# A change to a kernel

A Trainium2 kernel in raw Bass for eight cores. Each change is traced through the code before it is run; then its result is given, and at the end why.

## The inputs

From the reference program:

~~~python
D_MODEL = 2048
BATCH = 8
SEQ = 2048
DEPTH = 1
HEAD_DIM = 64
BLOCK = 128
SWA_WINDOW = 128
SWA_Q_HEADS = (D_MODEL // 2) // HEAD_DIM
SWA_KV_HEADS = max(1, SWA_Q_HEADS // 8)
SWA_GROUP = SWA_Q_HEADS // SWA_KV_HEADS
DIFF_V_DIM = 2 * HEAD_DIM
DIFF_HEADS = (D_MODEL // 2) // DIFF_V_DIM
D_FF = -(-(8 * D_MODEL) // (3 * 256)) * 256
PLE_DIM = 256
EPS = 1e-6
W_SWA_Q = SWA_Q_HEADS * HEAD_DIM
W_SWA_KV = SWA_KV_HEADS * HEAD_DIM
W_DIFF_QK = DIFF_HEADS * 2 * HEAD_DIM
W_DIFF_V = DIFF_HEADS * DIFF_V_DIM
IN_WIDTH = W_SWA_Q + 2 * W_SWA_KV + 2 * W_DIFF_QK + W_DIFF_V
SPLITS = tuple(int(c) for c in np.cumsum([W_SWA_Q, W_SWA_KV, W_SWA_KV, W_DIFF_QK, W_DIFF_QK]))
MIX_WIDTH = W_SWA_Q + W_DIFF_V
kernel_name = "hybrid_swa_sink_diff_attn_block"
def setup_inputs(seed: int = 0) -> dict:
    key = jax.random.key(seed)
    ks = jax.random.split(key, 24)
    f32 = jnp.float32
    def w(k, shape, fan_in):
        return jax.random.normal(k, shape, f32) * (fan_in ** -0.5)
    def gain(k, shape):
        return 1.0 + 0.01 * jax.random.normal(k, shape, f32)
    return {
        "x": jax.random.normal(ks[0], (BATCH, SEQ, D_MODEL), f32),
        "p": jax.random.normal(ks[1], (DEPTH, BATCH, SEQ, PLE_DIM), f32),
        "g_attn": gain(ks[2], (DEPTH, D_MODEL)),
        "w_in": w(ks[3], (DEPTH, D_MODEL, IN_WIDTH), D_MODEL),
        "qn_swa": gain(ks[4], (DEPTH, HEAD_DIM)),
        "kn_swa": gain(ks[5], (DEPTH, HEAD_DIM)),
        "sinks": jax.random.normal(ks[6], (DEPTH, SWA_Q_HEADS), f32),
        "qn_diff": gain(ks[7], (DEPTH, HEAD_DIM)),
        "kn_diff": gain(ks[8], (DEPTH, HEAD_DIM)),
        "lambda_q1": 0.1 * jax.random.normal(ks[9], (DEPTH, HEAD_DIM), f32),
        "lambda_k1": 0.1 * jax.random.normal(ks[10], (DEPTH, HEAD_DIM), f32),
        "lambda_q2": 0.1 * jax.random.normal(ks[11], (DEPTH, HEAD_DIM), f32),
        "lambda_k2": 0.1 * jax.random.normal(ks[12], (DEPTH, HEAD_DIM), f32),
        "g_sub": gain(ks[13], (DEPTH, DIFF_V_DIM)),
        "w_out": w(ks[14], (DEPTH, MIX_WIDTH, D_MODEL), MIX_WIDTH),
        "g_ffn": gain(ks[15], (DEPTH, D_MODEL)),
        "w_gate": w(ks[16], (DEPTH, D_MODEL, D_FF), D_MODEL),
        "w_up": w(ks[17], (DEPTH, D_MODEL, D_FF), D_MODEL),
        "w_down": w(ks[18], (DEPTH, D_FF, D_MODEL), D_FF),
        "g_ple": gain(ks[19], (DEPTH, D_MODEL)),
        "w_ple_gate": w(ks[20], (DEPTH, D_MODEL, D_MODEL), D_MODEL),
        "w_ple_proj": w(ks[21], (DEPTH, PLE_DIM, D_MODEL), PLE_DIM),
        "g_ple_out": gain(ks[22], (DEPTH, D_MODEL)),
    }
~~~

## The kernel

This version passes the check below. Parts that the changes do not touch are left out, as marked.

~~~python
import numpy as np
from contextlib import ExitStack
import concourse.bass as bass
import concourse.mybir as mybir
from concourse.bass_utils import run_bass_kernel_spmd
F32 = mybir.dt.float32
BF16 = mybir.dt.bfloat16
ALU = mybir.AluOpType
AF = mybir.ActivationFunctionType
AX = mybir.AxisListType
S = 2048
D = 2048
HT = S // 2
DFF = 5632
NF = DFF // 128
EPS = 1e-6
NEG = -30000.0
C_GATTN, C_GFFN, C_GPLE, C_GPO = 0, 16, 32, 48
C_QNS, C_KNS, C_QND, C_KND, C_GSUB = 64, 65, 66, 67, 68
C_SINK = 69
C_LQ1, C_LK1, C_LQ2, C_LK2 = 77, 141, 205, 269
C_SROW = 333
C_GSROW = 349
NCST = 480
class Once:
    def __init__(self, eng):
        self.eng = eng
        self.seen = {}
    def wait_ge(self, sem, v):
        if v > self.seen.get(sem.name, 0):
            self.eng.wait_ge(sem, v)
            self.seen[sem.name] = v
class Plan:
    def __init__(self):
        self.steps = []
        self.qk = []
        self.vc = []
        self.clk = 0.0
        self.soon = []
        self.busy = False
        self.ring = 0
        self.fil = []
        self.credit = 0.0
        self.nbank = 0
        self.banks = [7, 3, 4, 5, 6]
        self.nsc = 0
        self.nev = 0
        self.ntp = 0
        self.nod = 0
        self.build()
    def step(self, *s):
        self.steps.append(s)
    def spend(self, ns):
        self.clk += ns
        self.settle()
    def settle(self, force=False):
        if self.busy:
            return
        self.busy = True
        while self.soon:
            i = min(range(len(self.soon)), key=lambda a: self.soon[a][0])
            if self.soon[i][0] > self.clk and not force:
                break
            self.soon.pop(i)[1]()
        self.busy = False
    def later(self, ns, fn):
        self.soon.append((self.clk + ns, fn))
    def rbank(self):
        b = self.ring % 3
        self.ring += 1
        return b
    def pbank(self):
        b = self.banks[self.nbank % len(self.banks)]
        self.nbank += 1
        return b
    def fill(self, ns):
        self.credit += ns
        while self.fil and self.credit > 0:
            t0 = self.clk
            c, fn = self.fil.pop(0)
            fn()
            self.spend(c)
            self.credit -= self.clk - t0
    def fill_all(self):
        self.credit = 0.0
        while self.fil:
            c, fn = self.fil.pop(0)
            fn()
            self.spend(c)
    def fill_cost(self):
        return sum(c for c, _ in self.fil) * 1.1
    def qk_chunk(self, wi, c0, tc, dst):
        me = {}
        wait_ss = 4300 if wi < 8 else 3400
        def mm(k):
            if k == 0:
                me['ch'] = len(self.qk)
                self.qk.append((wi, c0, tc, self.pbank(), dst))
            self.step('mm', me['ch'], k)
            if k == 15:
                self.step('square', me['ch'])
                self.later(800, split)
        def split():
            self.step('split', me['ch'])
            self.later(wait_ss, ss)
        def ss():
            self.step('ss', me['ch'], self.rbank())
            self.clk += 432
            self.later(900, lambda: self.step('fin', me['ch']))
        return [(216, lambda k=k: mm(k)) for k in range(16)]
    def v_chunk(self, wi, c0, ncol, tb0, dst):
        me = {}
        nt = 512 // ncol
        def mm(i, k):
            if i == 0 and k == 0:
                me['vc'] = len(self.vc)
                self.vc.append((wi, c0, ncol, tb0, self.pbank(), dst))
            self.step('vm', me['vc'], i, k)
            if i == nt - 1 and k == 15:
                self.step('vout', me['vc'])
        return [(ncol * 0.43, lambda i=i, k=k: mm(i, k)) for i in range(nt) for k in range(16)]
    def wload(self, wi):
        return [(0, lambda: self.step('wload', wi))] if wi < 17 else []
    def head_qk(self, h, wi):
        out = []
        for tc in range(4):
            out += self.qk_chunk(wi, 0, tc, ('dq', h))
            out += self.qk_chunk(wi, 128, tc, ('dk', h))
        return out + self.wload(wi + 3)
    def pair_v(self, pr, wi, half):
        out = []
        for j in range(half * 4, half * 4 + 4):
            out += self.v_chunk(wi, 0, 256, j * 2, ('dv', pr, j))
        return out + (self.wload(wi + 3) if half == 1 else [])
    def head_zero(self, s, then):
        for i in range(4):
            self.later(300 + 4500 * i, lambda i=i: self.step('zero', s, i))
        self.later(300 + 4500 * 4, then)
    def build(self):
        for pc in range(4):
            self.step('stat', 0, pc)
            if pc == 0:
                self.step('wload', 0)
        self.step('wload', 1)
        self.step('statfin', 0, self.rbank())
        for k in range(16):
            self.step('norm', 0, k)
        self.step('wload', 2)
        for tc in range(4):
            jobs = [self.qk_chunk(0, 0, tc, ('sk', 0)), self.v_chunk(0, 128, 128, tc * 4, ('sv', tc))]
            for qi in range(4):
                jobs.append(self.qk_chunk(1 + qi // 2, (qi % 2) * 128, tc, ('sq', 0, qi)))
            if tc < 3:
                for pc, dl in enumerate((0, 1500, 5000, 8000)):
                    self.later(dl, lambda pc=pc, tc=tc: self.step('stat', tc + 1, pc))
                self.later(11500, lambda tc=tc: self.step('statfin', tc + 1, self.rbank()))
                for k in range(16):
                    self.later(12500 + 600 * k, lambda k=k, tc=tc: self.step('norm', tc + 1, k))
            if tc == 3:
                self.step('table')
            for ji, jb in enumerate(jobs):
                for c, fn in jb:
                    fn()
                    self.spend(c)
                if tc == 3 and ji in (1, 3, 5):
                    self.step('wload', 3 + ji // 2)
        self.nbank = 0
        self.banks = [3, 4, 5]
        for wi in (3, 4):
            for cc in range(2):
                for tc in range(4):
                    self.fil += self.qk_chunk(wi, cc * 128, tc, ('sq', 1, (wi - 3) * 2 + cc))
            self.fil += self.wload(wi + 3)
        self.local_group(0)
        self.step('ones', 0)
        self.head_zero(0, lambda: self.step('aug', 0))
        self.fil += self.pair_v(0, 5, 0) + self.pair_v(0, 5, 1) + self.head_qk(0, 6)
        self.local_group(1)
        vw = {1: 7, 2: 10, 3: 13}
        qw = [5, 8, 9, 11, 12, 14, 15, 16]
        for h in range(7):
            if h == 0:
                self.head_zero(1, lambda: self.step('aug', 1))
            else:
                self.step('aug', h + 1)
            if h < 6:
                pr = h // 2 + 1
                if h % 2 == 0:
                    self.step('ones', pr)
                self.fil += self.pair_v(pr, vw[pr], h % 2)
            self.fil += self.head_qk(h + 1, qw[h + 1])
            if h == 6:
                self.step('gramload')
            self.diff_head(h)
        self.fil += self.gram()
        self.diff_head(7)
        self.ring = 0
        self.tail = len(self.steps)
        self.rbank = lambda: 6
        self.settle(True)
    def local_group(self, g):
        ratio = self.fill_cost() / (31 * 2 * (216 + 112) + 16 * 240)
        q = []
        def front(n, par, kb):
            i = self.nsc
            self.nsc += 1
            self.step('lscore', i, g, n, par, kb, self.rbank())
            self.spend(216)
            self.fill(ratio * 216)
            return i
        def back(n, par, kb, i):
            self.step('lval', i, g, n, par, kb)
            self.spend(112)
            self.fill(ratio * 112)
            if kb == n:
                self.step('lout', i, g, n, par)
                if par == 1:
                    self.later(3000, lambda: tpose(n))
        def tpose(n):
            self.step('ltp', g, n, self.rbank())
            self.clk += 240
        for n in range(16):
            for par in range(2):
                for kb in ((n - 1, n) if n > 0 else (n,)):
                    q.append((n, par, kb, front(n, par, kb)))
                    if len(q) > 3:
                        back(*q.pop(0))
        while q:
            back(*q.pop(0))
        self.fill_all()
    def diff_head(self, h):
        bnd = 1600.0
        attn = 2 * sum((512 - max(0, j - 4 * c) * 128) * 0.84 for c in range(4) for j in range(4 * c + 4))
        ratio = max(0.0, (self.fill_cost() - 8 * bnd) / attn)
        q = []
        def front(c, m, j):
            n = 512 - max(0, j - 4 * c) * 128
            i = self.nsc
            self.nsc += 1
            self.step('score', i, h, c, m, j, self.rbank())
            self.spend(n * 0.42)
            self.fill(ratio * n * 0.42)
            return i
        def back(c, m, j, i):
            if j == 0:
                self.fill(bnd)
            self.step('val', i, h, c, m, j)
            n = 512 - max(0, j - 4 * c) * 128
            self.spend(n * 0.42)
            self.fill(ratio * n * 0.42)
            if j == 4 * c + 3:
                self.step('out', i, h, c, m)
                if m == 1:
                    self.later(4000, lambda: fin1(c))
        def fin1(c):
            self.step('orstd', h, c)
            self.later(1200, lambda: fin2(c))
        def fin2(c):
            self.step('onorm', h, c)
            self.later(3500, lambda: fin3(c))
        def fin3(c):
            self.step('tp', h, c, self.rbank())
            self.clk += 240
        for c in range(4):
            self.step('hook', h, c)
            for m in range(2):
                for j in range(4 * c + 4):
                    q.append((c, m, j, front(c, m, j)))
                    if len(q) > 3:
                        back(*q.pop(0))
        while q:
            back(*q.pop(0))
        self.fill_all()
    def gram(self):
        out = [(4000, lambda: None), (4500, lambda: None)]
        for m in range(2):
            for k in range(16):
                out.append((110, lambda m=m, k=k: self.step('gmm', m, k)))
        out.append((0, lambda: self.step('gout')))
        out.append((1500, lambda: None))
        for tc in range(4):
            for mt in range(2):
                for i in range(4):
                    out.append((216, lambda tc=tc, mt=mt, i=i: self.step('pmm', tc, mt, i)))
                out.append((1500, lambda tc=tc, mt=mt: self.step('pout', tc, mt)))
        return out
def build_nc():
    nc = bass.Bass("TRN2", target_bir_lowering=False)
    dt_in = lambda n, s, d=F32: nc.dram_tensor(n, s, d, kind="ExternalInput").ap()
    xT = dt_in("xT", [D, S])
    pT = dt_in("pT", [256, S])
    w_in = dt_in("w_in", [17, 128, 16, 256])
    w_out = dt_in("w_out", [8, 128, 16, 256])
    w_gate = dt_in("w_gate", [NF // 2, 128, 16, 256])
    w_up = dt_in("w_up", [NF // 2, 128, 16, 256])
    w_down = dt_in("w_down", [16, 128, NF, 128])
    w_pg = dt_in("w_pg", [8, 128, 16, 256])
    w_pp = dt_in("w_pp", [256, D])
    w_ppT = dt_in("w_ppT", [128, 16, 256])
    cstd = dt_in("cst", [128, NCST])
    tb_swa = dt_in("tb_swa", [128, 4096])
    aug = dt_in("aug", [48, S])
    tb_c = dt_in("tb_c", [128, 256])
    outT = nc.dram_tensor("outT", [D, S], F32, kind="ExternalOutput").ap()
    hbuf = nc.dram_tensor("hbuf", [D, S], F32, kind="Internal").ap()
    ybuf = nc.dram_tensor("ybuf", [D, S], BF16, kind="Internal").ap()
    r3buf = nc.dram_tensor("r3buf", [128, S], F32, kind="Internal").ap()
    r1buf = nc.dram_tensor("r1buf", [128, HT], F32, kind="Internal").ap()
    accbuf = nc.dram_tensor("accbuf", [128, HT], F32, kind="Internal").ap()
    vbuf = nc.dram_tensor("vbuf", [D, S], BF16, kind="Internal").ap()
    xv = xT.rearrange("(kc p) s -> p kc s", p=128)
    yv = ybuf.rearrange("(kc p) s -> p kc s", p=128)
    vbv = vbuf.rearrange("(kc p) s -> p kc s", p=128)
    aug_v = aug.rearrange("(h a r) s -> h a r s", h=8, a=2, r=3)
    tbl_v = tb_swa.rearrange("p (a b) -> p a b", a=8, b=512)
    w_pp_v = w_pp.rearrange("(kc p) n -> p kc n", p=128)
    pT_v = pT.rearrange("(kc p) s -> p kc s", p=128)
    plan = Plan()
    front, tail = plan.steps[:plan.tail], plan.steps[plan.tail:]
    QK, VC = plan.qk, plan.vc
    nqk = len(QK)
    ch_of = {(c[4], c[2]): i for i, c in enumerate(QK)}
    vc_of = {c[5]: i for i, c in enumerate(VC)}
    last_of_w = {}
    for st_ in plan.steps:
        if st_[0] == 'mm':
            last_of_w[QK[st_[1]][0]] = ('qk', st_[1])
        if st_[0] == 'vm':
            last_of_w[VC[st_[1]][0]] = ('v', st_[1])
    sc_end = {}
    for st_ in plan.steps:
        if st_[0] == 'score':
            sc_end[st_[2]] = st_[1]
    DVE_CASTS = min(i for i, c in enumerate(QK) if c[0] >= 8)
    ARENA_B = 204 * 1024
    with ExitStack() as st:
        T = lambda name, shape, dt: st.enter_context(nc.sbuf_tensor(name, shape, dt))
        sem = lambda name: st.enter_context(nc.semaphore(name))
        sems = lambda name, n: [sem("%s%d" % (name, i)) for i in range(n)]
        arena = T("arena", [128, ARENA_B // 2], BF16)
        cst = T("cstt", [128, NCST], F32)
        drv = T("drv", [128, 32], F32)
        ones_f = T("ones_f", [128, 128], F32)
        blk_b = T("blk_b", [128, 128], BF16)
        cb = T("cb", [128, 256], BF16)
        est = T("est", [128, 16], F32)
        sm = T("sm", [128, 64], F32)
        psall = st.enter_context(nc.psum_tensor("psall", [128, 4096], F32))
        ps = [psall[:, i * 512:(i + 1) * 512] for i in range(8)]
        psb = [a.bitcast(BF16) for a in ps]
        def at(kb, shape, dt):
            esz = 2 if dt == BF16 else 4
            n = int(np.prod(shape[1:]))
            off = int(kb * 1024)
            assert off + n * esz <= ARENA_B
            v = arena[:, off // 2:(off + n * esz) // 2]
            if dt != BF16:
                v = v.bitcast(dt)
            if len(shape) == 3:
                v = v.rearrange("p (a b) -> p a b", a=shape[1], b=shape[2])
            return v
        xpc = [at(142 + 8 * i, [128, 4, 512], F32) for i in range(6)]
        uT = at(0, [128, 16, S], BF16)
        wB = [at(64 + 8 * i, [128, 16, 256], BF16) for i in range(3)]
        uq = [at(88 + 16 * i, [128, 4, S], BF16) for i in range(2)]
        kg = [[at(120 + 8 * g + 4 * m, [128, S], BF16) for m in range(2)] for g in range(2)]
        vag = [at(136 + 3 * g, [128, 16, 66], BF16) for g in range(2)]
        tbl = at(152, [128, 8, 512], F32)
        yst = [at(168 + 4 * i, [128, 4, 512], BF16) for i in range(2)]
        ebuf = [at(176 + i, [128, 512], BF16) for i in range(6)]
        ta = [at(182 + 2 * i, [128, 512], F32) for i in range(3)]
        yk = [at(188 + i, [128, 512], BF16) for i in range(2)]
        sqn = [at(190 + 2 * i, [128, 512], F32) for i in range(2)]
        hi = [at(194 + i, [128, 512], BF16) for i in range(2)]
        lo = [at(196 + i, [128, 512], BF16) for i in range(2)]
        rt = [at(198 + 2 * i, [128, 512], F32) for i in range(3)]
        dq = [[at(88 + 16 * s_ + 4 * m, [128, S], BF16) for m in range(2)] for s_ in range(2)]
        dk = [[at(96 + 16 * s_ + 4 * m, [128, S], BF16) for m in range(2)] for s_ in range(2)]
        vd = [at(o, [128, 16, 130], BF16) for o in (142, 147, 120, 125)]
        atb = [at(o, [128, 4, 128], F32) for o in (130, 132)]
        od = [at(o, [128, 4, 128], F32) for o in (134, 168)]
        sqd = at(170, [128, 4, 128], F32)
        ytk = [at(o, [128, 4, 128], BF16) for o in (172, 173)]
        ys = [at(o, [128, 512], BF16) for o in (174, 175, 182)]
        acc_e = at(104, [128, 512], F32)
        acc_o = at(106, [128, 512], F32)
        sqx = [at(108 + 2 * i, [128, 512], F32) for i in range(4)]
        rtx = at(116, [128, 512], F32)
        lam_t = at(118, [128, 128], F32)
        pT_g = at(160, [128, 2, S], BF16)
        wpT = at(152, [128, 16, 256], BF16)
        ghi = at(88, [128, 2, 256], BF16)
        glo = at(89, [128, 2, 256], BF16)
        ptmp = at(184, [128, 512], F32)
        pss = [at(144 + 2 * i, [128, 512], F32) for i in range(4)]
        rstd3 = at(174, [128, S], F32)
        yT = at(0, [128, 16, S], BF16)
        wC = [at(64 + 8 * i, [128, 16, 256], BF16) for i in range(2)]
        ht = [at(80, [128, HT], F32), at(84, [128, HT], F32), at(144, [128, HT], F32)]
        xc = [at(o, [128, HT], F32) for o in (136, 140, 186, 190)]
        sqC = at(148, [128, HT], F32)
        rall = at(196, [128, S], F32)
        uF = at(88, [128, 16, HT], BF16)
        uc = [at(8 * i, [128, 8, 512], BF16) for i in range(7)]
        U11, U22, U1, U2, U5, U6, U7 = uc
        aT = at(56, [128, NF, HT], BF16)
        raw = [at(156 + 8 * i, [128, 16, 256], BF16) for i in range(3)]
        ext = [at(144 + 6 * i, [128, 24, 128], BF16) for i in range(2)]
        wd = [at(o, [128, 22, 128], BF16) for o in (144, 172, 150)]
        sil_at = lambda o: [at(o + 2 * i, [128, 512], F32) for i in range(4)]
        upt_at = lambda o: [at(o + 8 + 2 * i, [128, 512], F32) for i in range(2)]
        snap_at = lambda o: [[at(o + 12 + 6 * s_ + 2 * i, [128, 512], F32) for i in range(3)] for s_ in range(2)]
        bufs = [(sil_at(o), upt_at(o), snap_at(o)) for o in (180, 112)]
        hr = [[[at(120 + 8 * s_ + 4 * i, [128, HT], F32) for i in range(2)] for s_ in range(2)],
              [[at(156 + 4 * i, [128, HT], F32) for i in range(2)]] * 2]
        utmp = [[[at(136 + 2 * s_ + i, [128, 512], BF16) for i in range(2)] for s_ in range(2)],
                [[at(164 + 2 * s_ + i, [128, 512], BF16) for i in range(2)] for s_ in range(2)]]
        rs1 = at(168, [128, HT], F32)
        h1 = [at(180 + 4 * i, [128, HT], F32) for i in range(3)]
        us = [at(192 + 2 * i, [128, HT], BF16) for i in range(2)]
        sqE = at(196, [128, HT], F32)
        acc2 = at(200, [128, HT], F32)
        uP = [at(o, [128, 16, HT], BF16) for o in (0, 100)]
        wpp = at(40, [128, 2, D], BF16)
        pTb = at(48, [128, 2, S], BF16)
        wp = [at(o, [128, 16, 256], BF16) for o in (32, 56, 64, 72)]
        r3 = at(156, [128, S], F32)
        r2 = [at(164, [128, HT], F32), acc2]
        h3 = [at(80 + 4 * i, [128, HT], F32) for i in range(5)]
        o3 = [at(o, [128, HT], F32) for o in (132, 136, 140, 184)]
        sg = [at(144 + 2 * i, [128, 512], F32) for i in range(4)]
        tt = [at(172 + 2 * i, [128, 512], F32) for i in range(4)]
        maskb = cb[:, 0:128]
        ident = cb[:, 128:256]
        g_of = {'sk': cst[:, C_KNS:C_KNS + 1], 'sq': drv[:, 0:1], 'dq': drv[:, 1:2], 'dk': cst[:, C_KND:C_KND + 1]}
        gsr = cst[:, C_GSROW:C_GSROW + 128]
        gs_bc = bass.AP(gsr.tensor, gsr.offset, [list(gsr.ap[0]), [0, 4], [1, 128]])
        smc = lambda i: sm[:, i * 4:i * 4 + 4]
        def wide(ap, n):
            return bass.AP(ap.tensor, ap.offset, [list(ap.ap[0]), [1, 4], [0, n]])
        def O_of(h, m):
            b0 = (6, 4)[m] if h == 7 else 6
            return psall[:, b0 * 512:(b0 + 2) * 512].rearrange("p (a b) -> p a b", a=4, b=256), b0
        order = [(nb * 4 + n2, hf) for nb in range(4) for hf in (0, 1) for n2 in range(4)]
        H1C = [6, 5, 5]
        HTC = [11, 11, 10]
        NSTD = 3
        NBLK = NF
        RC = [15, 15, 14]
        WC = [11, 11, 10]
# ... lines 451 to 488 left out
        def tensor(pe):
# ... lines 490 to 493 left out
            def steps(todo):
                nonlocal nst, nev
                for p in todo:
                    kind = p[0]
                    if kind == 'statfin':
# ... lines 499 to 501 left out
                        w.wait_ge(s_acce, tc * 7 + 7)
                        pe.matmul(ps[b], lhsT=ones_f[:], rhs=acc_e, start=True, stop=False)
                        w.wait_ge(s_acco, tc * 7 + 7)
                        pe.matmul(ps[b], lhsT=ones_f[:], rhs=acc_o, start=False, stop=True).then_inc(s_stat, 1)
                        free[b] = (s_xln, tc + 1)
                    elif kind == 'mm':
                        ch, k = p[1], p[2]
                        wi, c0, tc, b, dst = QK[ch]
                        if k == 0:
                            w.wait_ge(*free[b])
                            w.wait_ge(d_wB[wi % 3], 16 * (wi // 3 + 1))
                        w.wait_ge(s_norm, tc * 16 + k + 1)
                        mm = pe.matmul(ps[b], lhsT=wB[wi % 3][:, k, c0:c0 + 128], rhs=uT[:, k, tc * 512:tc * 512 + 512],
                                       start=k == 0, stop=k == 15)
                        if k == 15:
                            mm.then_inc(s_mm, 1)
                            free[b] = (s_fin, ch + 1)
                    elif kind == 'ss':
                        ch, b = p[1], p[2]
                        w.wait_ge(*free[b])
                        w.wait_ge(*lo_done(ch))
                        pe.matmul(ps[b], lhsT=blk_b[:], rhs=hi[ch % 2], start=True, stop=False)
                        pe.matmul(ps[b], lhsT=blk_b[:], rhs=lo[ch % 2], start=False, stop=True).then_inc(s_ss, 1)
                        free[b] = (s_ln, ch + 1)
                    elif kind == 'vm':
                        vc, i, k = p[1], p[2], p[3]
                        wi, c0, ncol, tb0, b, dst = VC[vc]
                        if i == 0 and k == 0:
                            w.wait_ge(*free[b])
# ... lines 531 to 533 left out
                        mm = pe.matmul(ps[b][:, i * ncol:(i + 1) * ncol], lhsT=uT[:, k, t * 128:t * 128 + 128],
                                       rhs=wB[wi % 3][:, k, c0:c0 + ncol], start=k == 0, stop=k == 15)
                        if i == 512 // ncol - 1 and k == 15:
                            mm.then_inc(s_vm, 1)
                            free[b] = (s_vout, vc + 1)
                    elif kind == 'lscore':
# ... lines 540 to 544 left out
                        pe.matmul(ps[b], lhsT=kg[g][par][:, kb * 128:kb * 128 + 128], rhs=uq[g][:, :, n * 128:n * 128 + 128],
                                  start=True, stop=True).then_inc(s_sc, 1)
                        free[b] = (s_add, i + 1)
                    elif kind == 'lval':
# ... lines 549 to 555 left out
                        for q in range(4):
                            mm = pe.matmul(ps[ob][:, q * 128:q * 128 + 65], lhsT=ebuf[i % 6][:, q * 128:q * 128 + 128],
                                           rhs=vag[g][:, kb, 0:65], start=q == 0 and kb == max(n - 1, 0), stop=kb == n,
                                           skip_group_check=True)
                        mm.then_inc(s_val, 1)
                        if kb == n:
# ... lines 562 to 572 left out
                    elif kind == 'score':
                        i, h, c, m, j, b = p[1:]
                        N = 512 - max(0, j - 4 * c) * 128
# ... lines 576 to 579 left out
                        mm = pe.matmul(ps[b][:, 0:N], lhsT=dk[h % 2][m][:, j * 128:j * 128 + 128], rhs=dq[h % 2][m][:, q0:q0 + N],
                                       start=True, stop=j < 4 * c, skip_group_check=True)
                        if j >= 4 * c:
                            w.wait_ge(d_cb, 16)
                            mm = pe.matmul(ps[b][:, 0:128], lhsT=ident, rhs=maskb, start=False, stop=True, skip_group_check=True)
                        mm.then_inc(s_sc, 1)
                        free[b] = (s_exp, i + 1)
                    elif kind == 'val':
# ... lines 588 to 590 left out
                        V = vd[((h // 2) % 2) * 2 + h % 2]
# ... lines 592 to 597 left out
                        for q in range(jk, 4):
                            mm = pe.matmul(O[:, q, 0:129], lhsT=ebuf[i % 6][:, (q - jk) * 128:(q - jk) * 128 + 128],
                                           rhs=V[:, j, 0:129], start=j == 0 and q % 2 == 0, stop=j == 4 * c + q,
                                           skip_group_check=True)
                        mm.then_inc(s_val, 1)
                        if j == 4 * c + 3:
# ... lines 604 to 632 left out
            def oproj(n, pr, k0, k1):
# ... lines 634 to 639 left out
                for k in range(k0, k1):
# ... lines 641 to 645 left out
                    for t in range(2):
                        c0 = (2 * pr + t) * 512
                        mm = pe.matmul(ps[bb[t]], lhsT=wC[n // 2 % 2][:, k, (n % 2) * 128:(n % 2) * 128 + 128],
                                       rhs=yT[:, k, c0:c0 + 512], start=k == 0, stop=k == 15)
                        if k == 15:
                            mm.then_inc(s_op, 1)
# ... lines 652 to 659 left out
            for i in range(4):
                w.wait_ge(*free[4 + i])
                pe.matmul(ps[4 + i], lhsT=ones_f[:], rhs=pss[i], start=True, stop=True).then_inc(s_rm, 1)
                free[4 + i] = (s_rl, i + 1)
            for n in range(1, 16):
                for pr in range(2):
                    oproj(n, pr, 0, 16)
            def settle(b):
                w.wait_ge(*free[b])
            def plain_block(blk):
                w.wait_ge(*raw_ready(0, blk))
                for f2 in range(2):
                    bb = [4 * (blk % 2) + 2 * f2 + t for t in range(2)]
                    settle(bb[0])
                    settle(bb[1])
                    for k in range(16):
                        w.wait_ge(s_u, k + 1)
# ... lines 677 to 682 left out
                    if blk == 0 and f2 == 0:
                        w.wait_ge(s_haccv, 2)
                        for i in range(4):
                            settle(4 + i)
                            pe.matmul(ps[4 + i], lhsT=ones_f[:], rhs=rall[:, i * 512:i * 512 + 512], start=True,
                                      stop=True).then_inc(s_rm, 1)
                            free[4 + i] = (s_rl, i + 5)
            def seven_block(hf, blk):
                sb, gi = sb_of(hf, blk), hf * 22 + blk // 2
                W, E = raw[blk % 3], ext[blk % 2]
                P, Q, X, Y = [4 * (blk % 2) + i for i in range(4)]
                def product(bank, weights, c0, k0, u, first, done):
                    for k in range(8):
                        mm = pe.matmul(ps[bank], lhsT=weights[:, k0 + k, c0:c0 + 128], rhs=u[:, k, :], start=first and k == 0,
                                       stop=done and k == 7, skip_group_check=True)
                    mm.then_inc(s_prod, 1)
                w.wait_ge(s_comb, 2 * sb + 2)
                w.wait_ge(s_uc, 8 * (hf + 1))
                settle(P)
                product(P, W, 128, 0, U11, True, False)
                settle(Q)
                product(Q, W, 0, 8, U22, True, False)
                w.wait_ge(s_snap, 3 * sb + 1)
                product(P, W, 128, 8, U5, False, True)
                w.wait_ge(s_snap, 3 * sb + 2)
                product(Q, W, 0, 0, U2, False, True)
                settle(X)
                product(X, E, 0, 16, U1, True, False)
                settle(Y)
                product(Y, E, 0, 0, U6, True, True)
                w.wait_ge(s_snap, 3 * sb + 3)
                product(X, E, 0, 8, U7, False, True)
                free[P] = (s_w, 2 * sb + 1)
                free[Q] = (s_w, 2 * sb + 2)
                free[Y] = (s_c, 2 * sb + 1)
                free[X] = (s_c, 2 * sb + 2)
            def v_sums(hf, b0):
                for t in range(2):
                    settle(b0 + t)
                    pe.matmul(ps[b0 + t], lhsT=ones_f[:], rhs=r2[hf][:, t * 512:t * 512 + 512], start=True,
                              stop=True).then_inc(s_rm, 1)
                    free[b0 + t] = (s_rl, 2 * hf + t + 9)
            for hf in range(2):
# ... lines 726 to 730 left out
                for n in range(16):
                    di = hf * 16 + n
                    bb = ((0, 1), (2, 3), (4, 5), (6, 7))[n % 4]
                    if hf == 1 and n == 8:
                        w.wait_ge(d_acc, 32)
                        v_sums(0, 4)
                    settle(bb[0])
                    settle(bb[1])
                    for f in range(NF):
                        q = 2 * n + f // 22
# ... lines 741 to 751 left out
            for i, (n, hf) in enumerate(order):
# ... lines 753 to 758 left out
                def gate(k, t):
                    mm = pe.matmul(ps[gb[t]], lhsT=wp[wi % 4][:, k, (n % 2) * 128:(n % 2) * 128 + 128],
                                   rhs=u[:, k, t * 512:t * 512 + 512], start=k == 0, stop=k == 15)
                    if k == 15:
                        mm.then_inc(s_pg, 1)
                        free[gb[t]] = (s_sgs, 2 * i + t + 1)
                def proj():
                    settle(eb[0])
                    settle(eb[1])
                    for t in range(2):
                        for kc in range(2):
                            mm = pe.matmul(ps[eb[t]], lhsT=wpp[:, kc, n * 128:n * 128 + 128],
                                           rhs=pTb[:, kc, hf * HT + t * 512:hf * HT + t * 512 + 512], start=kc == 0, stop=kc == 1)
                        mm.then_inc(s_pp, 1)
                        free[eb[t]] = (s_tt, 2 * i + t + 1)
                if i < 31:
                    settle(gb[0])
                    settle(gb[1])
                    for k in range(16):
                        for t in range(2):
                            gate(k, t)
                    proj()
                else:
                    proj()
                    for t in range(2):
                        settle(gb[t])
                        for k in range(16):
                            gate(k, t)
# ... lines 787 to 789 left out
        def scalar(act):
# ... lines 791 to 794 left out
            def steps(todo):
                for p in todo:
# ... lines 797 to 841 left out
                    elif kind == 'ltp':
# ... lines 843 to 845 left out
                        if n % 4 == 0:
                            w.wait_ge(d_yst[n // 4 % 2], 16 * (g * 2 + n // 8))
                        c0 = (n % 4) * 128
                        act.activation(out=y[:, :, c0:c0 + 128], in_=psb[b][:, 0:512].rearrange("p (a b) -> p a b", a=4, b=128),
                                       func=AF.Copy).then_inc(s_yst, 1)
                    elif kind == 'score':
                        i, h, c, m, j, b = p[1:]
                        N = 512 - max(0, j - 4 * c) * 128
# ... lines 854 to 896 left out
            def copy_of(hf, blk, i, idx):
                sb = sb_of(hf, blk)
                w.wait_ge(s_prod, 7 * sb + idx)
                act.activation(out=set_of(hf, blk)[2][sb % 2][i], in_=ps[4 * (blk % 2) + i], func=AF.Copy).then_inc(s_snap, 1)
            def v_rstd(hf, b0):
                for t in range(2):
                    r = r2[hf][:, t * 512:t * 512 + 512]
                    w.wait_ge(s_rm, 2 * hf + t + 9)
                    act.activation(out=r, in_=ps[b0 + t], func=AF.Ln, scale=1.0 / D, bias=EPS).then_inc(s_rl, 1)
                    w.wait_ge(s_rl, 2 * hf + t + 9)
                    act.activation(out=r, in_=r, func=AF.Exp, scale=-0.5).then_inc(s_rs, 1)
# ... lines 908 to 960 left out
        def vector(dve):
# ... lines 962 to 989 left out
            def steps(todo):
                nonlocal nev, nrec, nsd
                for p in todo:
# ... lines 993 to 1008 left out
                    elif kind == 'split' and p[1] >= DVE_CASTS:
# ... lines 1010 to 1014 left out
                        dve.tensor_tensor(out=lo[ch % 2], in0=sqn[ch % 2], in1=hi[ch % 2], op=ALU.subtract).then_inc(s_lov, 1)
                    elif kind == 'fin':
                        ch = p[1]
                        wi, c0, tc, b, dst = QK[ch]
                        t0, t1 = tc * 512, tc * 512 + 512
                        gc = g_of[dst[0]]
                        w.wait_ge(s_rt, ch + 1)
                        if dst[0] == 'sq':
                            dve.scalar_tensor_tensor(out=uq[dst[1]][:, dst[2], t0:t1], in0=ps[b], scalar=gc, in1=rt[ch % 3],
                                                     op0=ALU.mult, op1=ALU.mult).then_inc(s_fin, 1)
                        else:
                            if dst[0] == 'sk':
                                lo_t, hi_t = kg[0][0], kg[1][1]
                            else:
                                w.wait_ge(s_zero, 1 + 4 * (dst[1] % 2 + 1))
                                lo_t, hi_t = (dq if dst[0] == 'dq' else dk)[dst[1] % 2]
                            dve.scalar_tensor_tensor(out=lo_t[0:64, t0:t1], in0=ps[b][0:64, :], scalar=gc[0:64, :],
                                                     in1=rt[ch % 3][0:64, :], op0=ALU.mult, op1=ALU.mult)
                            dve.scalar_tensor_tensor(out=hi_t[64:128, t0:t1], in0=ps[b][64:128, :], scalar=gc[64:128, :],
                                                     in1=rt[ch % 3][64:128, :], op0=ALU.mult, op1=ALU.mult).then_inc(s_fin, 1)
                    elif kind == 'vout':
                        vc = p[1]
                        wi, c0, ncol, tb0, b, dst = VC[vc]
                        nt = 512 // ncol
                        src = ps[b].rearrange("p (a b) -> p a b", a=nt, b=ncol)
                        w.wait_ge(s_vm, vc + 1)
                        if dst[0] == 'sv':
                            dve.tensor_copy(out=vag[0][:, tb0:tb0 + nt, 0:64], in_=src[:, :, 0:64])
                            dve.tensor_copy(out=vag[1][:, tb0:tb0 + nt, 0:64], in_=src[:, :, 64:128]).then_inc(s_vout, 1)
                        else:
                            v0 = dst[1] % 2 * 2
                            dve.tensor_copy(out=vd[v0][:, tb0:tb0 + nt, 0:128], in_=src[:, :, 0:128])
                            dve.tensor_copy(out=vd[v0 + 1][:, tb0:tb0 + nt, 0:128], in_=src[:, :, 128:256]).then_inc(s_vout, 1)
# ... lines 1048 to 1054 left out
                    elif kind == 'lout':
                        i, g, n, par = p[1:]
                        O = ps[6 + par].rearrange("p (a b) -> p a b", a=4, b=128)
# ... lines 1058 to 1068 left out
                    elif kind == 'out':
                        i, h, c, m = p[1:]
                        o = h * 4 + c
                        O = O_of(h, m)[0]
# ... lines 1073 to 1075 left out
                        w.wait_ge(s_rec, nev + 1)
                        dst = atb[o % 2] if m == 0 else od[o % 2]
                        dve.tensor_tensor(out=dst, in0=O[:, :, 0:128], in1=wide(r4, 128), op=ALU.mult).then_inc(s_oev, 1)
                        nev += 1
                        if m == 1:
                            w.wait_ge(s_oev, nev)
                            dve.scalar_tensor_tensor(out=dst, in0=dst, scalar=drv[:, 3:4], in1=atb[o % 2], op0=ALU.mult,
                                                     op1=ALU.add).then_inc(s_od, 1)
                            w.wait_ge(s_od, o + 1)
                            w.wait_ge(d_yst[0], 64)
                            dve.tensor_tensor(out=sqd, in0=dst, in1=dst, op=ALU.mult).then_inc(s_odq, 1)
                            w.wait_ge(s_odq, o + 1)
                            dve.reduce_sum(out=smc(8 + o % 8), in_=sqd, axis=AX.X).then_inc(s_osum, 1)
# ... lines 1089 to 1137 left out
            def weight_sums(hf, blk):
                sb = sb_of(hf, blk)
                W, E = raw[blk % 3], ext[blk % 2]
# ... lines 1141 to 1175 left out
            def product(blk, gi, c, x, sil_no):
                f, t = 2 * (blk // 2) + c // 2, c % 2
                w.wait_ge(s_sil, 4 * gi + sil_no)
                dve.tensor_tensor(out=aT[:, f, t * 512:t * 512 + 512], in0=x, in1=set_of(gi // 22, blk)[0][c], op=ALU.mult).then_inc(s_a, 1)
            KN = {1: 0, 2: 1, 4: 2, 6: 3, 7: 4, 9: 5, 11: 6, 12: 7}
            KK = {0: (0, 1), 1: (2,), 2: (3, 4), 3: (5,), 4: (6, 7), 5: ()}
            for hf in range(2):
                for blk in range(NBLK):
                    gi, sb, up = hf * 22 + blk // 2, sb_of(hf, blk), blk % 2
                    sl, ut, sn = set_of(hf, blk)
                    B = [ps[4 * up + i] for i in range(4)]
# ... lines 1187 to 1249 left out
            for i, (n, hf) in enumerate(order):
                gb, eb = ((0, 1), (2, 3)) if i % 2 == 0 else ((4, 5), (6, 7))
                def gated(t):
                    v = 2 * i + t
                    w.wait_ge(s_pg, v + 1)
                    w.wait_ge(s_rs, hf * 2 + t + 9)
                    dve.tensor_tensor(out=sg[v % 4], in0=ps[gb[t]], in1=r2[hf][:, t * 512:t * 512 + 512], op=ALU.mult).then_inc(s_sgs, 1)
                def p_term(t):
                    v = 2 * i + t
                    c0 = hf * HT + t * 512
                    w.wait_ge(s_pp, v + 1)
                    w.wait_ge(d_r3, 32)
                    w.wait_ge(s_out, v - 3)
                    dve.scalar_tensor_tensor(out=tt[v % 4], in0=ps[eb[t]], scalar=cst[:, C_GPO + n:C_GPO + n + 1],
                                             in1=r3[:, c0:c0 + 512], op0=ALU.mult, op1=ALU.mult).then_inc(s_tt, 1)
                def times(t):
                    v = 2 * i + t
                    w.wait_ge(s_sig, v + 1)
                    w.wait_ge(s_tt, v + 1)
                    dve.tensor_tensor(out=tt[v % 4], in0=tt[v % 4], in1=sg[v % 4], op=ALU.mult).then_inc(s_tm, 1)
# ... lines 1270 to 1285 left out
        def gpsimd(pool):
# ... lines 1287 to 1291 left out
            def free_w(wi):
                kind, c = last_of_w[wi]
                w.wait_ge(s_mm if kind == 'qk' else s_vm, c + 1)
            def steps(todo):
                nonlocal nz
# ... lines 1297 to 1372 left out
            def load_raw(hf, blk):
                pool.dma_start(out=raw[blk % 3], in_=(w_gate, w_up)[blk % 2][blk // 2]).then_inc(d_raw[blk % 3], 16)
            def load_wd(q):
                pool.dma_start(out=wd[q % 3], in_=w_down[q // 2][:, q % 2 * 22:q % 2 * 22 + 22, :]).then_inc(d_wd[q % 3], 16)
            def block_done(hf, blk):
                if std(hf, blk):
                    w.wait_ge(s_std, 4 * blk + 4)
                else:
                    w.wait_ge(s_prod, 7 * sb_of(hf, blk) + 7)
# ... lines 1382 to 1446 left out
        def sync(sp):
            w = Once(sp)
            def load_x(i):
                tc, pc = i // 4, i % 4
                sp.dma_start(out=xpc[i % 6], in_=xv[:, pc * 4:(pc + 1) * 4, tc * 512:(tc + 1) * 512]).then_inc(d_x[i % 6], 16)
            def load_xc(oi):
                n, pr = oi // 2, oi % 2
                sp.dma_start(out=xc[oi % 4], in_=xT[n * 128:(n + 1) * 128, pr * HT:(pr + 1) * HT]).then_inc(d_xc[oi % 4], 16)
            def load_y(k0, k1):
                sp.dma_start(out=yT[:, k0:k1, :], in_=yv[:, k0:k1, :]).then_inc(d_yT[k0 // 14], 16)
            def steps(todo):
                for p in todo:
                    kind = p[0]
                    if kind == 'norm' and p[2] % 4 == 3:
                        i = p[1] * 4 + p[2] // 4
                        if i + 6 < 16:
                            w.wait_ge(s_norm, 4 * i + 4)
                            load_x(i + 6)
                    elif kind == 'fin' and QK[p[1]][4][0] == 'sk':
                        tc = QK[p[1]][2]
                        t0, t1 = tc * 512, tc * 512 + 512
# ... lines 1468 to 1488 left out
                    elif kind == 'hook' and p[1:] == (7, 0):
                        w.wait_ge(s_mm, nqk)
                        w.wait_ge(s_vm, len(VC))
                        for q in range(2):
                            w.wait_ge(d_yst[q], 64)
# ... lines 1494 to 1521 left out
            def load_hr(hf, kk):
                for i in range(2):
                    k = kk + 8 * i
                    if hf == 0:
                        w.wait_ge(d_ht[2 * k % 3], 16 * (2 * k // 3 + 1))
                    sp.dma_start(out=hr[hf][kk % 2][i], in_=hbuf[k * 128:(k + 1) * 128, hf * HT:(hf + 1) * HT]).then_inc(d_hr[kk % 2], 16)
# ... lines 1528 to 1534 left out
            def load_h3(i):
                n, hf = order[i]
                w.wait_ge(d_h1s[n % 3], 16 * (hf * H1C[n % 3] + n // 3 + 1))
                if hf == 0:
                    w.wait_ge(d_h1s[n % 3], 16 * H1C[n % 3])
                sp.dma_start(out=h3[i % 5], in_=hbuf[n * 128:(n + 1) * 128, hf * HT:(hf + 1) * HT]).then_inc(d_h3[i % 5], 16)
            def load_v(hf, gk):
                for q in range(2):
                    w.wait_ge(d_us[q], 128 * (hf + 1))
                sp.dma_start(out=uP[hf][:, gk * 4:(gk + 1) * 4, :],
                             in_=vbv[:, gk * 4:(gk + 1) * 4, hf * HT:(hf + 1) * HT]).then_inc(d_v, 16)
            for hf in range(2):
                def load_h1(n):
                    sp.dma_start(out=h1[n % 3], in_=hbuf[n * 128:(n + 1) * 128, hf * HT:(hf + 1) * HT]).then_inc(d_h1[n % 3], 16)
# ... lines 1549 to 1612 left out
def _tables():
# ... lines 1614 to 1618 left out
    for kind in range(2):
        dist = (q - k) if kind == 0 else (q - k + 128.0)
        valid = (dist >= 0) & (dist < 128)
        for g in range(2):
            for par in range(2):
                for i in range(4):
                    H = 8 * g + 2 * i + par
# ... lines 1626 to 1637 left out
def _pack_consts(g_attn, g_ffn, g_ple, g_ple_out, qn_swa, kn_swa, qn_diff, kn_diff, g_sub, sinks, lq1, lk1, lq2, lk2):
# ... lines 1639 to 1643 left out
    c[:, C_QNS] = np.tile(qn_swa, 2)
    c[:, C_KNS] = np.tile(kn_swa, 2)
    c[:, C_QND] = np.tile(qn_diff, 2)
    c[:, C_KND] = np.tile(kn_diff, 2)
# ... lines 1648 to 1662 left out
def _blocks(w, nc):
    k, n = w.shape
    return np.ascontiguousarray(w.reshape(k // 128, 128, n // nc, nc).transpose(2, 1, 0, 3))
def _w_in_cols():
    r = lambda a, n: list(range(a, a + n))
    cols = r(1024, 256) + r(0, 1024)
    qk = lambda h: r(1280 + h * 128, 128) + r(2304 + h * 128, 128)
    vv = lambda pr: r(3328 + pr * 256, 256)
    cols += vv(0) + qk(0) + vv(1) + qk(1) + qk(2) + vv(2) + qk(3) + qk(4) + vv(3) + qk(5) + qk(6) + qk(7)
    return np.asarray(cols)
def kernel(x, p, g_attn, w_in, qn_swa, kn_swa, sinks, qn_diff, kn_diff,
# ... lines 1674 to 1690 left out
    for b in range(8):
        m = dict(shared)
        m["xT"] = np.ascontiguousarray(x[b].T)
        m["pT"] = np.ascontiguousarray(p[0, b].T)
        in_maps.append(m)
    nc = build_nc()
    res = run_bass_kernel_spmd(nc, in_maps, core_ids=list(range(8)))
# ... lines 1698 to 1700 left out
~~~

## The check

Each version is built for the chip and then run in the instruction-level simulator with its race detector on. The run must end, and the outputs must be finite and agree with the reference within bounds. A version can fail by a data race, a semaphore race, a deadlock, NaN or inf, wrong values, a read of memory that it has not written, or a refusal by the build. The simulator fills memory that was never written with NaN and refuses most reads of bytes that still belong to an earlier tile.

## Change 1, to the kernel above

~~~diff
--- before.py
+++ after.py
@@ -39,6 +39,7 @@
         self.soon = []
         self.busy = False
         self.ring = 0
+        self.nring = 3
         self.fil = []
         self.credit = 0.0
         self.nbank = 0
@@ -66,7 +67,7 @@
     def later(self, ns, fn):
         self.soon.append((self.clk + ns, fn))
     def rbank(self):
-        b = self.ring % 3
+        b = self.ring % self.nring
         self.ring += 1
         return b
     def pbank(self):
@@ -165,7 +166,8 @@
                 if tc == 3 and ji in (1, 3, 5):
                     self.step('wload', 3 + ji // 2)
         self.nbank = 0
-        self.banks = [3, 4, 5]
+        self.banks = [4, 5]
+        self.ring, self.nring = 0, 4
         for wi in (3, 4):
             for cc in range(2):
                 for tc in range(4):
@@ -192,6 +194,7 @@
             if h == 6:
                 self.step('gramload')
             self.diff_head(h)
+        self.ring, self.nring = 0, 3
         self.fil += self.gram()
         self.diff_head(7)
         self.ring = 0
@@ -223,7 +226,7 @@
             for par in range(2):
                 for kb in ((n - 1, n) if n > 0 else (n,)):
                     q.append((n, par, kb, front(n, par, kb)))
-                    if len(q) > 3:
+                    if len(q) > 4:
                         back(*q.pop(0))
         while q:
             back(*q.pop(0))
@@ -266,7 +269,7 @@
             for m in range(2):
                 for j in range(4 * c + 4):
                     q.append((c, m, j, front(c, m, j)))
-                    if len(q) > 3:
+                    if len(q) > 4:
                         back(*q.pop(0))
         while q:
             back(*q.pop(0))
~~~

### Trace

1. The hunks in order.
   - `nring` = 3 is added to Plan.
   - `rbank` takes modulo `nring`.
   - After the first projections, `banks` goes from [3,4,5] to [4,5], and the ring restarts over PSUM banks 0 to 3.
   - Before `gram`, the ring returns to banks 0 to 2.
   - The score queues of `local_group` and `diff_head` hold one more entry (`> 4`).

2. Deeper queues: can exp overwrite a live `ebuf[i % 6]`? Before `front` of score i, the vals up to i-5 are already emitted. Slot i%6 was last read by val i-6, which comes earlier in the plan. Score i on a four-bank ring follows at latest the drain of score i-4, also earlier. The extra entry fits six slots. The ScalarE waits for it are left out.

3. Ring bank 3: at the switch its owner is a projection chunk. The first phase makes 24 `pbank` calls (6 jobs × 4 tc) over [7,3,4,5,6]. Calls 18 to 23 belong to tc=3: sk→5, sv→6, sq0→7, sq1→3, sq2→4, sq3→5. Bank 3 therefore belongs to sq1, two chunks before the switch.

4. When does a chunk release its bank? `mm` with k=15 sets `free[b] = (s_fin, ch + 1)`. The plan puts split 800 after that, ss `wait_ss` later (4300 for wi < 8), then `clk += 432`, and fin 900 after that. So ss is planned at least 5100 after the last matmul, and fin at about 6432. In that chain ss is itself a TensorE step, and `fin` waits on `s_rt`, which follows ss. Any TensorE step planned before ss(ch) that waits for `s_fin` ≥ ch+1 stops the queue that must issue ss(ch).

5. One chunk's time with nothing interleaved: 16 × 216 = 3456, plus 432 for one ss falling inside it, 3888. Bank 3's sq1 ended about 7776 before the switch, later than 6432, so its fin is planned already. Ring bank 3 is not the trouble at the start.

6. First fill chunk under the new list: `nbank = 0` and `banks = [4, 5]` give bank 4. Its owner is sq2. After sq2's last matmul comes sq3: 3456, plus sq1's ss at 5100 after sq1's end, which is about 1212 into sq3, making 3888. Then `local_group(0)` runs the first `front`: `spend(216)` brings 4104, and `fill(ratio * 216)` at once pops the first `mm` with k=0. Is ss(sq2) planned by 4104? It comes at 5100 or later, so no.

7. What does TensorE do there? `if k == 0: w.wait_ge(*free[b])` asks for `s_fin` ≥ ch(sq2)+1. TensorE walks its steps with `for p in todo`, in plan order, so ss(sq2) stands behind this wait. Without ss there is no `s_ss`, hence no rstd in `rt`, hence no `fin` and no increment. Could a fin of another chunk satisfy the count? Fins come in chunk order, and reaching ch(sq2)+1 requires this chunk's own fin. The wait never ends.

8. Does the old list avoid it? With [3,4,5] the first fill chunk takes bank 3, sq1's, whose fin was planned by 6432 against about 7992. The second takes bank 4 a chunk later, at 4104 + at least 3456 = 7560 after sq2's end. Both margins are positive, which agrees with the passing kernel and with the time model.

9. Is it only the start? Fill of group 0 is 16 chunks, 16·16·216·1.1 = 60826, over 24176, ratio about 2.52. Credit is 2.52 × 20336 ≈ 51200 against 16 × 3888 = 62208 needed, so almost three chunks remain for `fill_all`, back to back. With two banks, the last chunk waits on the one two before it, 3888 after that one's end and before its ss at 5100. The same cycle recurs there; a transpose or two of 240 does not close the gap.

10. Remaining hunk: before head 7 the ring drops to 0 to 2, leaving bank 3 for other use. The banks and waits of `gmm` and `pmm` are in left-out lines, so nothing is concluded; the kernel does not get that far.

11. Weighing: the deeper queues and the four-bank ring hold up where printed. Two projection banks do not cover the ss latency in the plan. The first fill matmul is certain to wait on a semaphore that only a later TensorE step can lead to, whatever the timing on the machine, since plan order is fixed at build. The forecast is a hang at the start of the first local group.

Verdict before the run: it deadlocks (chance of passing: 3 in 100).

### Result

The version deadlocked.

~~~text
DeadlockException: Deadlock detected!
simulate(): machine quiescent with 5 timeline(s) still parked — deadlock:
  Core 0: DVE waits for PE, PE waits for DVE.
  Core 0: DVE is stuck at I-24864 (EventSemaphore, just before kernel.py:1056): s_sc (Sem191) is 1 and must be >= 2. PE I-806 (Matmult, kernel.py:548) would add 1, but comes 6 instructions after I-800, where PE is stuck; 762 more instructions would add to it.
  Core 0: PE is stuck at I-800 (EventSemaphore, just before kernel.py:517): s_fin (Sem188) is 18 and must be >= 19. DVE I-24869 (TensorScalarPtr, kernel.py:1026) would add 1, but comes 5 instructions after I-24864, where DVE is stuck; 81 more instructions would add to it.
  Core 0: PL is stuck at I-30079 (EventSemaphore, just before kernel.py:1321): s_hia (Sem181) is 20 and must be >= 21. ACT I-20065 (Activation, kernel.py:832) would add 1, but comes 27 instructions after I-20038, where ACT is stuck; 23 more instructions would add to it.
  Core 0: SP is stuck at I-31382 (EventSemaphore, just before kernel.py:1481): s_yst (Sem199) is 0 and must be >= 4. ACT I-20073 (Activation, kernel.py:852) would add 1, but comes 35 instructions after I-20038, where ACT is stuck; 31 more instructions would add to it.
  Core 0: ACT is stuck at I-20038 (EventSemaphore, just before kernel.py:844): s_add (Sem192) is 1 and must be >= 2. DVE I-24865 (TensorTensor, kernel.py:1056) would add 1, but comes 1 instruction after I-24864, where DVE is stuck; 122 more instructions would add to it.
~~~

## Trying a fix

Steps 6 and 7 found this. Chunk 18 is sq2 of tc=3, so PE I-800 waits on its bank 4 for `s_fin` ≥ 19. DVE I-24869 supplies that count behind I-24864, which needs `s_sc` ≥ 2 from PE I-806. The whole chain through `fin` must precede bank reuse in the plan.

~~~diff
--- before.py
+++ after.py
@@ -41,4 +41,5 @@
         self.ring = 0
         self.nring = 3
+        self.owed = set()
         self.fil = []
         self.credit = 0.0
@@ -74,4 +75,7 @@
         b = self.banks[self.nbank % len(self.banks)]
         self.nbank += 1
+        while b in self.owed:
+            self.clk = max(self.clk, min(t for t, _ in self.soon))
+            self.settle()
         return b
     def fill(self, ns):
@@ -97,5 +101,7 @@
             if k == 0:
                 me['ch'] = len(self.qk)
-                self.qk.append((wi, c0, tc, self.pbank(), dst))
+                me['b'] = self.pbank()
+                self.owed.add(me['b'])
+                self.qk.append((wi, c0, tc, me['b'], dst))
             self.step('mm', me['ch'], k)
             if k == 15:
@@ -108,5 +114,8 @@
             self.step('ss', me['ch'], self.rbank())
             self.clk += 432
-            self.later(900, lambda: self.step('fin', me['ch']))
+            self.later(900, fin)
+        def fin():
+            self.step('fin', me['ch'])
+            self.owed.discard(me['b'])
         return [(216, lambda k=k: mm(k)) for k in range(16)]
     def v_chunk(self, wi, c0, ncol, tb0, dst):
~~~

`pbank` now advances the planned clock, one pending event at a time, until the `fin` of the bank's last chunk stands in the plan. This covers q/k and v chunks, fills and `fill_all`, and keeps four ring banks and deeper queues. Clock jumps shift `zero`, `ltp` and `tp` among the fills, and they count against fill credit. The main risks are left-out waits for the fifth queued score and the `gmm` or `pmm` use of bank 3. Passing seems likely. Chance of passing: 80 in 100.

The patched version passed the check.

The pass confirms that planning `fin` before `pbank` reuses its bank removes the deadlock, with both projection banks and the four-bank ring kept; the patched version was not run on a chip. It cures the fault by plan order. It gives up fill placement: the jumped time is charged to `credit`, so more chunks may fall to `fill_all`. Holding the chunk back in `fill` would be another place, but `fill_all` would then need a guard of its own. Planning the whole chain through `fin` before the reuse is enough, though the "must" above is stricter than needed: `ss` has to come first, but a `fin` planned later is safe if nothing ahead of it on its engine needs a TensorE step behind the wait. No hunk was tested alone.

## Why change 1 failed

In-order engines stay free of a cycle when every step that leads to a count stands in the plan before the wait for it. Here the rule comes from `free[b] = (s_fin, ch + 1)` and one shared list of steps. Before the change no line enforced it: between projection chunks in one bank, the rotation over five banks in the first phase and over [3, 4, 5] after it, set against the delays in `later`, kept each `fin` ahead. In-order queues with semaphore waits would hang a chip too.

The trace in hindsight. The forecast was right. Steps 4, 6 and 7 decided it: from the start of sq2's last matmul, its `ss` comes at 5100 or later, against a bank reused at about 4320. Of the first phase's 24 `pbank` calls 20 are for q/k chunks, and sq2 of tc=3 is the nineteenth of those, which gives the 19 that step 7 left as ch(sq2)+1.

Steps 6 and 9 count the 5100 from the last matmul's end, but `self.later(800, split)` runs before that matmul's 216 is spent, so from the end it is 4884 at least; 4104 and 3888 are still earlier. Step 8's "planned by 6432" is a least value and not a limit, because an event runs only at the first `settle` after it is due: sq1's `fin` comes at about 6700 from the start of its last matmul, still before the reuse. Step 2's limit of score i-4 is false as well: `ss` and `ltp` also draw ring banks, so score i can follow the drain of a later score, though one still earlier in the plan.

Step 2 left ScalarE's waits open, and step 10 the `gram` lines. The deadlock settles neither, but the patched version passed with the four-bank ring, its return to 3 before `gram` and the deeper queues all in place. Step 9's second recurrence was never reached; in the patched version the loop over `owed` in `pbank` guards against it.

To carry over. When a build-time plan reuses a PSUM bank sooner, check that no step leading to the bank's release, on the same in-order engine or on another, stands behind the wait for it or behind a step that needs one after that wait. Planning all of them before the wait is enough; here compare one chunk's planned time with the delay to its `ss` and `fin`.
